# A change to a kernel

A Trainium2 kernel in raw Bass. Each change is traced through the code before it is run; then its result is given, and at the end why.

## The inputs

From the reference program:

~~~python
D_MODEL = 1024
BATCH = 1
SEQ = 512
DEPTH = 1
DEC_BATCH = 8
DEC_SEQ = 1
PAST_LEN = 1024
PAGE_SIZE = 128
MIX_WIDTH = D_MODEL
MLA_WIDTH = D_MODEL // 2
POOL_WIDTH = MIX_WIDTH - MLA_WIDTH
MLA_HEADS = 4
V_HEAD = MLA_WIDTH // MLA_HEADS
QK_NOPE = 128
QK_ROPE = 64
Q_LORA = 384
KV_LORA = 256
MLA_SCALE = (QK_NOPE + QK_ROPE) ** -0.5
Q_BLOCK = 128
POOL_WINDOWS = (2, 4, 8, 16)
POOL_GROUPS = len(POOL_WINDOWS)
POOL_GROUP_W = POOL_WIDTH // POOL_GROUPS
POOL_STATE = max(POOL_WINDOWS) - 1
N_MEM = 256
MEM_HEADS = 4
MEM_HEAD_DIM = D_MODEL // MEM_HEADS
MEM_SCALE = MEM_HEAD_DIM ** -0.5
D_FF = -(-8 * D_MODEL // (3 * 256)) * 256
IN_WIDTH = Q_LORA + KV_LORA + QK_ROPE + POOL_WIDTH
ROPE_THETA = 10000.0
EPS = 1e-6
kernel_name = "hymba_mla_pool_memxattn_step"
~~~

The reference program's inputs, by name, type and shape:

~~~text
x_prompt: float32 [1, 512, 1024]
x_sample: float32 [8, 1, 1024]
mem_prompt: float32 [1, 256, 1024]
cache_kv_latent: float32 [1, 80, 128, 256]
cache_k_rope: float32 [1, 80, 128, 64]
cache_pool: float32 [1, 8, 15, 512]
cache_mem_k: float32 [1, 8, 256, 4, 256]
cache_mem_v: float32 [1, 8, 256, 4, 256]
page_table: int32 [8, 8]
norm_mix: float32 [1, 1024]
w_in: float32 [1, 1024, 1216]
q_norm: float32 [1, 384]
w_uq: float32 [1, 384, 768]
kv_norm: float32 [1, 256]
w_uk: float32 [1, 256, 4, 128]
w_uv: float32 [1, 256, 4, 128]
w_pool: float32 [1, 4, 128, 128]
pool_scale: float32 [1, 512]
w_out: float32 [1, 1024, 1024]
norm_x: float32 [1, 1024]
mem_norm: float32 [1, 1024]
w_xq: float32 [1, 1024, 1024]
w_mk: float32 [1, 1024, 1024]
w_mv: float32 [1, 1024, 1024]
w_xo: float32 [1, 1024, 1024]
norm_ffn: float32 [1, 1024]
w_gate: float32 [1, 1024, 2816]
w_up: float32 [1, 1024, 2816]
w_down: float32 [1, 2816, 1024]
norm_final: float32 [1024]
~~~

## The kernel

This version passes the check below. Parts that the changes do not touch are left out, as marked.

~~~python
from contextlib import ExitStack
import numpy as np
import concourse.bass as bass
from concourse import mybir
F32 = mybir.dt.float32
F32R = mybir.dt.float32r
I32 = mybir.dt.int32
U32 = mybir.dt.uint32
ALU = mybir.AluOpType
ACT = mybir.ActivationFunctionType
AX = mybir.AxisListType.X
P = 128
D = 1024
KD = D // P
TP = 512
NB = 8
T = TP + NB
TH = T // 2
HALF = [(0, TH), (TH, T)]
PROMPT = [(0, TH), (TH, TP)]
# ... lines 21 to 43 left out
RING = 7
IN_TILES = [("ckv", 0), ("ckv", 1), ("krx",), ("up", 3), ("up", 2), ("up", 1), ("up", 0), ("cq", 0), ("cq", 1), ("cq", 2)]
S_IN = 0
S_UK = S_IN + 10
S_POOL = S_UK + 1
S_UQ = S_POOL + 1
S_UV = S_UQ + 3
S_OUT0 = S_UV + 1
# ... lines 52 to 57 stand in the diff
MEM_TILES = ([("mm", j) for j in range(4)] + [("mv", 0, i) for i in (0, 1)] + [("mm", 4), ("mm", 5)] +
             [("mv", 1, i) for i in (0, 1)] + [("mm", 6), ("mm", 7)] + [("mv", h, i) for h in (2, 3) for i in (0, 1)])
S_MEM = S_XQ + KD
S_XO = S_MEM + len(MEM_TILES)
S_FFN = S_XO + KD
# ... lines 63 to 75 left out
        self.at = {k: n for n, k in enumerate(keys)}
# ... lines 77 to 81 left out
def bank_order():
# ... lines 83 to 131 left out
    for m in range(KD):
        o += [("xq", m, f) for f in (0, 1)]
# ... lines 134 to 156 left out
def val_order():
# ... lines 158 to 176 left out
    for b in range(1, NB):
        if b in ADDED:
            o += [("xo1", ADDED[b], 0)]
        o += [("turned", b)]
    o += [("bias",), ("own_p",), ("spread_p",), ("xo1", 4, 0), ("rows",), ("xo1", 5, 0)]
    for n, m in enumerate(OUT_ORDER):
        o += [("xo1", m, f) for f in (0, 1) if f or m >= NFIRST]
# ... lines 184 to 199 left out
def split_order():
# ... lines 201 to 211 left out
    o += [("pv", NH - 1), ("ot",), ("uvs",)]
    for n, m in enumerate(OUT_ORDER):
        o += [("xo1", m, f) for f in (0, 1)]
        if n == MT_AT:
# ... lines 216 to 222 stand in the diff
    o += [("xo2", m, f) for m in range(KD) for f in (0, 1)]
    o += [("h", j, f) for j in range(NF) for f in (0, 1)]
# ... lines 225 to 231 stand in the diff
BY_REST = ("kn", "un", "v")
BY_LOW = ("ot", "py", "pt", "uvs", "mt", "xq", "mv", "cpt", "cpv", "cot")
BY_VALUE = {
    "ssq": lambda norm, *f: ("ms", norm) + f,
    "gain": lambda: ("gT",), "gain2": lambda: ("gT2",), "xs": lambda: ("xs1",), "bc": lambda: ("bc",), "bk": lambda: ("c", 1, 0), "cp": lambda: ("cpT",),
    "in": in_value, "qls": lambda: ("qls",),
    "o": lambda m, f: ("xo1", m, f), "xo": lambda m, f: ("xo2", m, f),
# ... lines 239 to 241 left out
def build(nc, a, consts, outs):
    (y_p, y_s, o_kvp, o_krp, o_poolp, o_mk, o_mv, o_kvs, o_krs, o_pools) = outs
    BANK, VAL, SPLIT = Order(bank_order()), Order(val_order()), Order(split_order())
    REST = Order(rest_order())
    ctx = ExitStack()
    with ctx:
        base = -(-nc.sbuf_base // 64) * 64
        RB = T * 4
        where = {"at": base}
        def take(n):
            at = where["at"]
            where["at"] = at + -(-n // 32) * 32
            assert where["at"] <= nc.sbuf_usable_end, where["at"]
            return at
        def at(name, shape, dt, offset):
            return nc.alloc_sbuf_tensor_at(name, [P] + shape, dt, offset=offset)
        def keep(name, shape, dt=F32):
            return at(name, shape, dt, take(4 * int(np.prod(shape))))
        xT = keep("xT", [KD, T])
        wraw = keep("wraw", [RAW, 1024])
# ... lines 262 to 268 stand in the diff
        row_in_page = small[:, 4 * 16:4 * 16 + 1]
        is_sample = small[:, 4 * 16 + 1:]
        ones = keep("ones", [P])
        fold = keep("fold", [SQ])
        gT = keep("gT", [64])
        o_rstd = where["at"]
# ... lines 275 to 277 left out
        sq = keep("sq", [TH])
        o_tmp = where["at"]
        tmp = keep("tmp", [4, TH])
# ... lines 281 to 307 left out
        g0 = where["at"]
        g1 = nc.sbuf_usable_end
        where["at"] = g0
# ... lines 311 to 316 left out
        o_keys = where["at"]
        kk = keep("kk", [TP], F32R)
        kl = keep("kl", [2, TP], F32R)
        o_wuk = where["at"]
# ... lines 321 to 363 left out
        o_pool = where["at"]
# ... lines 365 to 386 left out
        g_end = where["at"]
        where["at"] = g0
        q_hi = keep("q_hi", [KD, TP], F32R)
        q_lo = keep("q_lo", [KD, TP], F32R)
# ... lines 391 to 408 left out
        sqx = at("sqx", [TH], F32, o_tmp + 2048)
# ... lines 410 to 417 left out
        accx = at("accx", [T], F32, where["at"])
        Pv_pad = keep("Pv_pad", [NB * (VW + 1) + SQ])
        co_nat = keep("co_nat", [MD])
        qcs = keep("qcs", [KD, NB])
        q_by = [at(f"q_by{i}", [2, MD], F32, o) for i, o in enumerate((o_rstd + 2048, o_rstd + 4096, o_tmp, take(2048)))]
        q_rows = nc.dram_tensor("q_rows", [NH, NB, MD], F32, kind="Internal").ap()
        where["at"] = a0
        h_hi = keep("h_hi", [NF, T], F32R)
        h_lo = keep("h_lo", [NF, T], F32R)
        gate = keep("gate", [2, TH])
        sig = keep("sig", [2, TH])
        upv = keep("upv", [2, TH])
        hv = keep("hv", [2, TH])
# ... lines 431 to 436 left out
        ps = ctx.enter_context(nc.psum_tensor("ps", [P, 8, 512], F32))
        accO = ps[:, RING]
        accS = ps[:, RING, KVL:KVL + TPP * SQ]
        def sem(name):
            return ctx.enter_context(nc.semaphore(name))
        bank_full = [sem(f"bank_full{i}") for i in range(RING)]
        bank_free = [sem(f"bank_free{i}") for i in range(RING)]
# ... lines 444 to 448 left out
        rest_hi, rest_left, rest_lo = sem("rest_hi"), sem("rest_left"), sem("rest_lo")
# ... lines 450 to 463 left out
        fold_set = sem("fold_set")
        part_set = sem("part_set")
        folded = sem("folded")
        q_zero = sem("q_zero")
# ... lines 468 to 473 stand in the diff
        pv_done = sem("pv_done")
        inv_made = sem("inv_made")
        inv_placed = sem("inv_placed")
        pad_set = sem("pad_set")
# ... lines 478 to 483 left out
        s_summed = sem("s_summed")
        v_used = sem("v_used")
        vpad_set = sem("vpad_set")
        co_set = sem("co_set")
# ... lines 488 to 494 stand in the diff
        stored = sem("stored")
        kv_st = [sem(f"kv_st{i}") for i in (0, 1)]
        y_st = sem("y_st")
        g_row_in = sem("g_row_in")
# ... lines 499 to 508 left out
        def full(eng, key):
            n = BANK[key]
            eng.wait_ge(bank_full[n % RING], n // RING + 1)
            return ps[:, n % RING]
        own_frees = [0] * RING
        free_count = {}
        for n, key in enumerate(bank_order()):
            if key[0] not in BY_LOW + BY_REST and key[0] not in BY_VALUE and key[0] not in ("sc", "xt"):
                own_frees[n % RING] += 1
                free_count[key] = own_frees[n % RING]
        def copied(eng, c):
            if c % 2:
                eng.wait_ge(hi, SPLIT["x1", c] + 1)
            else:
                eng.wait_ge(val, VAL["x1", c] + 1)
# ... lines 524 to 529 stand in the diff
                eng.wait_ge(rest_lo, REST[key] + 1)
            elif key[0] in BY_VALUE:
                eng.wait_ge(val, VAL[BY_VALUE[key[0]](*key[1:])] + 1)
            elif key[0] == "sc":
                eng.wait_ge(part_set, key[1] + 1)
            else:
                eng.wait_ge(bank_free[BANK[key] % RING], free_count[key])
        def frees(ins, key):
            assert key in free_count
            ins.then_inc(bank_free[BANK[key] % RING], 1)
        w_in, w_uq, w_uv = a["w_in"][0], a["w_uq"][0], a["w_uv"][0]
        def columns(w, c0, k0=0, k1=KD, n=P):
# ... lines 542 to 546 left out
        for c0 in in_cols:
# ... lines 548 to 566 left out
        for key in MEM_TILES:
# ... lines 568 to 584 left out
        def used(eng, s):
            if s >= S_DOWN:
                m, part = divmod(s - S_DOWN, 3)
                if part == 2:
                    full(eng, ("d", m, 1))
                else:
                    eng.wait_ge(down_used, 2 * m + part + 1)
            elif s >= S_FFN:
                j, i = divmod(s - S_FFN, 2)
                full(eng, ("gu"[i], j, 1))
            elif s >= S_XO:
                full(eng, ("xo", s - S_XO, 1))
            elif s >= S_MEM:
                key = MEM_TILES[s - S_MEM]
                if key[0] == "mv" and key[2] == 0:
                    eng.wait_ge(mv_half, key[1] + 1)
                else:
                    full(eng, key[0:2])
            elif s >= S_XQ:
                full(eng, ("xq", s - S_XQ, 1))
            elif s >= S_OUT:
                full(eng, ("o", OUT_ORDER[s - S_OUT], 1))
            elif S_OUT0 <= s < S_UVS:
                full(eng, ("o", s - S_OUT0, 0))
            elif s >= S_UK:
                full(eng, {S_UQ: ("ur", 1, 1), S_UQ + 1: ("un", 1, 1), S_UQ + 2: ("un", 3, 1), S_UK: ("kn", NH - 1),
                           S_POOL: ("py", 0, 1), S_UV: ("v", 3), S_UVS: ("uvs",)}[s])
            else:
                full(eng, ("in", s - S_IN, 1))
# ... lines 614 to 616 left out
        def w(s, k, c0=0, n=P):
# ... lines 618 to 623 left out
        def spent(eng, g, i):
            eng.wait_ge(q_spent, 2 * g + i + 1)
        def cached(eng, n):
            eng.wait_ge((k_in + v_in)[n], 16)
# ... lines 628 to 630 left out
        def store_y(eng, t):
            n = rows_of(t)
            dst = y_p[0, t * P:(t + 1) * P, :] if t < 4 else y_s.rearrange("b t d -> (b t) d")
            eng.dma_start(dst, x_rows[0:n, t, :]).then_inc(y_st, 16)
        block = ctx.enter_context(nc.Block())
        @block.sync
        def _(sp):
# ... lines 638 to 644 left out
            sp.dma_start(ident[:, :], consts[:, 0:P]).then_inc(ident_in, 16)
# ... lines 646 to 673 left out
            for s in range(S_OUT + 3, S_XQ + 2):
# ... lines 675 to 678 left out
                elif s < S_OUT + 8:
                    load_kv(s - S_OUT - 5)
            full(sp, ("o", KD - 1, 1))
            for b in range(3, 7):
                load_kv(b)
                load_w(S_XQ + b - 1)
            for s in range(S_XQ + 6, S_MEM + 2):
                load_w(s)
            for i in range(2, len(MEM_TILES) + 2):
                load_w(S_MEM + i)
                if i == 3:
                    full(sp, ("xq", KD - 1, 1))
# ... lines 691 to 694 left out
                elif i in (9, 10, 11):
                    spent(sp, 8, 1)
                    load_kv(NB + i - 8)
                elif i in (12, 13):
                    full(sp, ("cs", 1, 1))
                    load_kv(NB + i - 8)
                elif i in (14, 15):
# ... lines 702 to 716 left out
        def _(gp):
# ... lines 718 to 806 left out
            for n, (h, i) in enumerate(units()):
# ... lines 808 to 813 left out
                elif i == 2:
                    gp.wait_ge(rest_left, REST["v", 3] + 1)
                else:
                    full(gp, ("rotq", 1, 1))
                gp.tensor_scalar(inv_diag[i][:, :], ident[:, :], stat[:, 3, i:i + 1], 0.0, ALU.mult, ALU.add).then_inc(inv_placed, 1)
# ... lines 819 to 825 left out
            gp.wait_ge(val, VAL["xo1", OUT_ORDER[-1], 1] + 1)
# ... lines 827 to 843 left out
        def _(act):
            splits = [0]
            def split_w(s):
# ... lines 847 to 851 left out
                for c0, c1 in pieces(s):
                    act.activation(whi[:, s % SPL, c0:c1], wraw[:, s % RAW, c0:c1], ACT.Copy).then_inc(w_hi, 1)
            def high(key, dst, src, scale=1.0):
                assert SPLIT[key] == splits[0], key
                splits[0] += 1
                act.activation(dst, src, ACT.Copy, scale=scale).then_inc(hi, 1)
# ... lines 858 to 908 left out
            def turned_weights():
# ... lines 910 to 912 left out
                act.activation(copies[:, :, :, :], ident[:, :].rearrange("p (k x) -> p k x", x=SQ).unsqueeze(2)
                               .to_broadcast([P, P // SQ, P // SQ, SQ]), ACT.Copy).then_inc(copies_made, 1)
                act.activation(ident_r[:, :], ident[:, :], ACT.Copy).then_inc(mask_made, 1)
                act.activation(mask_r[:, :], mask[:, :], ACT.Copy, scale=1e-8).then_inc(mask_made, 1)
                act.activation(minus_r[:, :], ident[:, :], ACT.Copy, scale=-1.0).then_inc(mask_made, 1)
            def gained(m):
                for f, (c0, c1) in enumerate(HALF):
                    after(("cq", m, f))
                    high(("cq", m, f), cqg_hi[:, m, c0:c1], cq[:, m, c0:c1], gain(G_Q + m))
            def pooled(g):
                act.wait_ge(pm_made, 4 - g)
                high(("pm", g), pm_hi[g], pm[(3 - g) % 2][:, :], 1.0 / WINDOWS[g])
            rests = [0]
            def rest_high(key, dst, src):
                assert REST[key] == rests[0]
                rests[0] += 1
                act.activation(dst, src, ACT.Copy).then_inc(rest_hi, 1)
            def rest_low(key, dst, src):
                act.wait_ge(rest_left, REST[key] + 1)
                act.activation(dst, src, ACT.Copy).then_inc(rest_lo, 1)
            def keys_high(h):
                rest_high(("kn", h), kn_hi[:, h, :], full(act, ("kn", h)))
            def keys_low(h):
                rest_low(("kn", h), kn_lo[:, h, :], full(act, ("kn", h)))
            def query_high(h, f):
                c0, c1 = PROMPT[f]
                b = full(act, ("un", h, f))
                if f:
                    act.activation(qs[:, h, :], b[:, TH - NB:TH], ACT.Copy).then_inc(qs_raw, 1)
                rest_high(("un", h, f), A_hi[:, h, c0:c1], b[:, 0:c1 - c0])
            def query_low(h, f):
                c0, c1 = PROMPT[f]
                rest_low(("un", h, f), A_lo[:, h, c0:c1], full(act, ("un", h, f))[:, 0:c1 - c0])
            def value_high(t):
                rest_high(("v", t), v_hi[:, t, :], full(act, ("v", t)))
            def value_low(t):
                rest_low(("v", t), v_lo[:, t, :], full(act, ("v", t)))
            def pool_out(g, f):
                c0, c1 = HALF[f]
                high(("py", g, f), A_hi[:, 4 + g, c0:c1], full(act, ("py", g, f))[:, 0:TH], gain(G_PS + g))
            def rotary_raw(p):
                for f, (c0, c1) in enumerate(HALF):
                    stage(("ur", p, f), qx[:, p, c0:c1], full(act, ("ur", p, f))[:, 0:TH])
            def rotary_high(g):
                for f, (c0, c1) in enumerate(PROMPT):
                    after(("qr", g, f))
                    act.activation(qr[0:RP, 2 * g, c0:c1], qx[0:RP, g, c0:c1], ACT.Copy)
                    high(("qr", g, f), qr[RP:P, 2 * g + 1, c0:c1], qx[RP:P, g, c0:c1])
            for m in range(10):
# ... lines 962 to 964 left out
                if m == 4:
                    for f, (c0, c1) in enumerate(PROMPT):
                        after(("kr", f))
                        high(("kr", f), kk[:, c0:c1], kr[:, c0:c1])
                    roots("nkv", n1)
                if m == 6:
                    for r in (0, 1):
                        after(("c", r, 0))
                        high(("c", r), cT_hi[:, r, :], cT[:, r, 0:TP])
# ... lines 974 to 1022 left out
            query_low(0, 0)
            query_high(1, 0)
            query_low(0, 1)
            rotary_high(0)
            query_high(1, 1)
            query_low(1, 0)
            split_w(S_OUT0)
            query_high(2, 0)
            query_low(1, 1)
            query_high(2, 1)
            query_low(2, 0)
            rotary_high(1)
            query_high(3, 0)
            query_low(2, 1)
            query_high(3, 1)
            query_low(3, 0)
            split_w(S_OUT0 + 1)
            value_high(0)
            query_low(3, 1)
# ... lines 1042 to 1046 left out
            def exps(n):
# ... lines 1048 to 1050 left out
                frees(act.activation(prob[i][:, :], b[:, 0:(i + 1) * P], ACT.Exp, bias=stat[:, 1, i:i + 1],
                                     scale=q_scale[:, i:i + 1], accum_out=stat[:, 2, i:i + 1]), ("s", h, i))
            def attended(h):
                act.wait_ge(pv_done, h + 1)
                high(("pv", h), A_hi[:, h, 0:TP], accO)
# ... lines 1056 to 1060 left out
            for i in range(P // SQ):
                group = slice(SQ * i, SQ * (i + 1))
                ins = act.activation(q_diag_by[group, :, i, :], x[group, 0:NK * NB * NH].rearrange("p (x h) -> p x h", h=NH), ACT.Copy)
# ... lines 1064 to 1067 left out
            for n, (h, i) in enumerate(us):
# ... lines 1069 to 1071 left out
                for k0, k1, r in most:
                    act.activation(PT_hi[h % 2][:, r, :], turned[:, k0:k1, :], ACT.Copy)
                high(("pt", h, i), PT_hi[h % 2][:, rows, :], turned[:, j0:j1, :])
# ... lines 1075 to 1082 left out
            for b in range(NB):
# ... lines 1084 to 1086 left out
                act.activation(S_part[b % 2][:, :], x[:, 0:TPP * SQ], ACT.Copy).then_inc(part_set, 1)
# ... lines 1088 to 1094 left out
            act.activation(S[:, :, :].rearrange("p j t -> p (j t)"), accS, ACT.Exp, bias=srow[:, 5:6], scale=MLA_SCALE,
                           accum_out=srow[:, 6:7]).then_inc(s_exp, 1)
            act.activation(srow[0:SQ, 8:9], srow[0:SQ, 7:8], ACT.Exp, bias=srow[0:SQ, 5:6], scale=MLA_SCALE).then_inc(s_exp, 1)
            high(("ot",), ols_hi[:, :, :, :], full(act, ("ot",))[:, 0:2 * SQ].rearrange("p (r b h) -> p r h b", r=2, b=NB))
            split_w(S_OUT)
            high(("uvs",), A_hi[:, 0:NH, TP:T], full(act, ("uvs",))[:, 0:NH * NB].rearrange("p (h b) -> p h b", h=NH))
            split_w(S_OUT + 1)
            for n, m in enumerate(OUT_ORDER):
# ... lines 1103 to 1107 left out
                for f, (c0, c1) in enumerate(HALF):
                    after(("xo1", m, f))
                    high(("xo1", m, f), B_hi[:, m, c0:c1], xT[:, m, c0:c1], gain(G_X + m))
                if n == MT_AT - 2:
                    roots("mem", mem_ss[:, 2:4])
                if n == MT_AT:
                    for k in range(4):
# ... lines 1115 to 1126 stand in the diff
                    roots("nx", rx[:, 0:4])
            stores = [0]
            def store(dst, h):
                i = stores[0] % 2
                stores[0] += 1
# ... lines 1132 to 1138 left out
            def key_tile(j):
# ... lines 1140 to 1148 left out
                high(("mm", j), mk_hi[:, j // 2 % 2, j % 2, :], kv_T[:, j % 4, :])
# ... lines 1150 to 1154 left out
            def value_tile(h):
# ... lines 1156 to 1160 left out
                act.activation(dst, b, ACT.Copy).then_inc(v_staged, 1)
# ... lines 1162 to 1165 left out
                high(("mv", h), mv_hi[:, h % 2, :, :], b)
                act.wait_ge(v_staged, h + 1)
                store(o_mv, h)
            def cexps(h):
# ... lines 1170 to 1172 left out
                for ip in (0, 1):
                    b = full(act, ("cs", h, ip))
                    for i in (0, 1):
                        c = 2 * ip + i
                        ins = act.activation(Pc[:, h % 2, ip, i, :], b[:, i * NMEM:(i + 1) * NMEM], ACT.Exp,
                                             bias=cstat[:, 1, h % 2, c:c + 1], scale=x_scale[:, 0, c:c + 1],
                                             accum_out=cstat[:, 2, h % 2, c:c + 1])
                    frees(ins, ("cs", h, ip))
            def turned(h):
                for mb in (0, 1):
# ... lines 1183 to 1187 left out
                    high(("cpt", h, mb), PTc_hi[:, mb, :], b)
            def mixed(h):
                if h < 2:
                    spent(act, 8, 1)
                else:
# ... lines 1193 to 1198 stand in the diff
                key_tile(j)
            split_next(("mv", 0, 0))
            cexps(0)
            key_rows(0)
# ... lines 1203 to 1205 left out
            act.activation(Pcs[:, :, :, :], Dc[:, :, :, :], ACT.Exp, scale=MEM_SCALE).then_inc(c_exp, 1)
# ... lines 1207 to 1226 left out
            act.activation(co_nat[:, :], accO[:, 0:MD], ACT.Copy).then_inc(co_set, 1)
            high(("cot",), by_chunk(A_hi), by_row(full(act, ("cot",))))
# ... lines 1229 to 1231 left out
            for m in range(KD):
                split_w(S_XO + m + 2)
                for f, (c0, c1) in enumerate(HALF):
                    after(("xo2", m, f))
                    high(("xo2", m, f), B_hi[:, m, c0:c1], xT[:, m, c0:c1], gain(G_FFN + m))
            for j in range(NF):
# ... lines 1238 to 1244 left out
                for f, (c0, c1) in enumerate(HALF):
                    after(("h", j, f))
                    high(("h", j, f), h_hi[:, j, c0:c1], hv[:, f, :])
# ... lines 1248 to 1267 left out
            for t in (1, 3):
                act.activation(x_rows[:, t, :], x_rows[:, t, :], ACT.Copy, scale=y_rstd[:, t:t + 1]).then_inc(y_act, 1)
# ... lines 1270 to 1273 left out
        def _(dve):
# ... lines 1275 to 1289 left out
            def rest(dst, src, high, g=None):
                if g is None:
                    return dve.tensor_tensor(dst, src, high.bitcast(F32), ALU.subtract)
                return dve.scalar_tensor_tensor(dst, src, g, high.bitcast(F32), ALU.mult, ALU.subtract)
            def low(key, dst, src, high, g=None):
# ... lines 1295 to 1297 left out
                rest(dst, src, high, g).then_inc(lo, 1)
# ... lines 1299 to 1304 left out
            def inverse_rms(norm, width, dst):
                for f, (c0, c1) in enumerate(HALF):
                    b = full(dve, ("ssq", norm, f))
                    value(("ms", norm, f), dve.tensor_scalar(dst[:, c0:c1], b[:, 0:TH], 1.0 / width, EPS, ALU.mult, ALU.add))
                dve.wait_ge(root, ROOTS.index(norm) + 1)
                step(dve.reciprocal(dst[:, :], dst[:, :]))
            def add_residual(key, out_key, m, f):
# ... lines 1312 to 1314 left out
                ins = dve.tensor_tensor(xT[:, m, c0:c1], b[:, 0:TH], xT[:, m, c0:c1], ALU.add)
                value(out_key, ins)
            def scaled(key, dst, r, f, out_key):
# ... lines 1318 to 1320 left out
                ins = dve.tensor_tensor(dst, b[:, 0:TH], r[:, c0:c1], ALU.mult)
# ... lines 1322 to 1325 left out
            dve.tensor_reduce(fold[:, :], ident[:, :].rearrange("p (g x) -> p x g", x=SQ), AX, ALU.add).then_inc(fold_set, 1)
# ... lines 1327 to 1359 left out
            for t in range(4):
                dve.tensor_scalar(n1_diag[:, t, :], ident[:, :], n1[:, t:t + 1], None, ALU.mult)
            value(("n1d",), dve.tensor_scalar(n1_diag_s[0:NB, :], ident[0:NB, 0:NB], n1[0:NB, 4:5], None, ALU.mult))
            def rope(x, dst, rot_key, f, out_key):
# ... lines 1364 to 1367 left out
                frees(dve.tensor_tensor(tmp[:, 1, :], b[:, 0:TH], rope_s[:, c0:c1], ALU.mult), rot_key)
                freed(dve, rot_key)
                value(out_key, dve.tensor_tensor(dst[:, c0:c1], tmp[:, 0, :], tmp[:, 1, :], ALU.add))
            def evicted(m):
                key = IN_TILES[m]
                for f, (c0, c1) in enumerate(HALF):
                    if key[0] == "cq":
                        dst = cq[:, key[1], c0:c1]
                    elif key[0] == "ckv":
                        dst = cT[:, key[1], c0:c1]
                    elif key[0] == "krx":
# ... lines 1379 to 1454 left out
            for g in (0, 1):
# ... lines 1456 to 1463 left out
                for f, (c0, c1) in enumerate(PROMPT):
# ... lines 1465 to 1505 left out
            def turn_first(part):
# ... lines 1507 to 1509 left out
                elif part == 1:
# ... lines 1511 to 1553 left out
            for b in range(1, NB):
                if b in ADDED:
                    add_residual(("o", ADDED[b], 0), ("xo1", ADDED[b], 0), ADDED[b], 0)
# ... lines 1557 to 1570 left out
            value(("own_p",), dve.tensor_scalar(diag[0:SQ, :], ident[0:SQ, 0:SQ], srow[0:SQ, 8:9], None, ALU.mult))
# ... lines 1572 to 1582 left out
            add_residual(("o", 4, 0), ("xo1", 4, 0), 4, 0)
# ... lines 1584 to 1589 left out
            add_residual(("o", 5, 0), ("xo1", 5, 0), 5, 0)
# ... lines 1591 to 1595 left out
            def residual_low(m, f):
                c0, c1 = HALF[f]
                low(("xo1", m, f), B_lo[:, m, c0:c1], xT[:, m, c0:c1], B_hi[:, m, c0:c1], gain(G_X + m))
            split_w(S_OUT + 1)
            for n, m in enumerate(OUT_ORDER):
                split_w(S_OUT + n + 2)
                for f in (0, 1):
                    if f or m >= NFIRST:
                        add_residual(("o", m, f), ("xo1", m, f), m, f)
# ... lines 1605 to 1641 left out
            for m in range(KD):
                split_w(S_XQ + m + 2)
                if m == 0:
                    b = full(dve, ("ssq", "nxs"))
                    step(dve.memset(rx[:, 4:5], 1.0))
# ... lines 1647 to 1653 stand in the diff
                        dve.tensor_copy(qcs[:, m, :], b[:, TH - NB:TH]).then_inc(qcs_set, 1)
                    low(("xq", m, f), q_lo[:, m, c0:c1], b[:, 0:c1 - c0], q_hi[:, m, c0:c1])
                if m == 6:
                    b = full(dve, ("ssq", "nx"))
                    value(("ms", "nx"), dve.tensor_scalar(rx[:, 0:4], b[:, 0:4], 1.0 / D, EPS, ALU.mult, ALU.add))
# ... lines 1659 to 1707 left out
            value(("cdiag",), dve.tensor_scalar(diag[0:NB * NH, :], ident[0:NB * NH, 0:NB * NH], top, None, ALU.mult))
# ... lines 1709 to 1755 left out
            for j in range(NF):
# ... lines 1757 to 1762 left out
                for f, (c0, c1) in enumerate(HALF):
                    b = full(dve, ("u", j, f))
                    settle()
                    ins = dve.tensor_tensor(upv[:, f, :], b[:, 0:TH], rstd[:, c0:c1], ALU.mult)
# ... lines 1767 to 1808 left out
        def _(pe):
            uses, order = [0], bank_order()
            def out(key):
                n = BANK[key]
                assert n == uses[0], key
                uses[0] += 1
                if n >= RING:
                    freed(pe, order[n - RING])
                return ps[:, n % RING]
            def filled(ins, key):
                ins.then_inc(bank_full[BANK[key] % RING], 1)
# ... lines 1820 to 1829 left out
            def tile(key, s, rights, c0=0, n=TH, last_low=None):
                b = out(key)
                for k, right in enumerate(rights):
                    if last_low and k == len(rights) - 1:
                        split(last_low)
                    ins = mm3(b[:, 0:n], w(s, k, c0), right, k == 0, k == len(rights) - 1)
                filled(ins, key)
                return ins
            def sum_squares(norm, order):
                for f, (c0, c1) in enumerate(HALF):
                    pe.wait_ge(sums, 2 * order + f + 1)
                    key = ("ssq", norm, f)
                    filled(pe.matmul(out(key)[:, 0:TH], ones[:, :], acc[:, c0:c1], start=True, stop=True), key)
# ... lines 1843 to 1845 left out
            def turn_x(t, c):
                return pe.transpose(xt[c][:, t * P:(t + 1) * P], x_nat[:, t, c * P:(c + 1) * P], ident[:, :])
# ... lines 1848 to 1954 left out
            held = {}
            def minus_high(key, high):
                pe.wait_ge(rest_hi, REST[key] + 1)
                pe.matmul(held[key], minus_r[:, :], high, start=False, stop=True, skip_group_check=True).then_inc(rest_left, 1)
# ... lines 1959 to 1996 left out
            def rotated(g):
                for f, (c0, c1) in enumerate(HALF):
                    freed(pe, ("ur", g, f))
                    filled(pe.matmul(out(("rotq", g, f))[:, 0:TH], perm[:, :], qx[:, g, c0:c1], start=True, stop=True),
                           ("rotq", g, f))
            before = []
            for h in range(NH):
# ... lines 2004 to 2007 left out
                for f, (c0, c1) in enumerate(PROMPT):
                    key = ("un", h, f)
                    b = out(key)
                    held[key] = b[:, 0:c1 - c0]
                    for k, right in enumerate(latent[f]):
                        ins = mm3(b[:, 0:TH], w(S_UQ + 1 + h // 2, k, h % 2 * P), right, k == 0, k == KQ - 1)
# ... lines 2014 to 2018 left out
            for t in range(4):
                b = out(("v", t))
                held["v", t] = b
# ... lines 2022 to 2052 left out
            def scores(h, i):
                if i == 0:
                    pe.wait_ge(rest_lo, REST["un", h, 1] + 1)
# ... lines 2056 to 2084 left out
            pe.wait_ge(rest_lo, REST["v", 3] + 1)
            def first_out(chunks):
                for k in chunks:
                    ins = mm3(b_first[:, 0:TH], w(S_OUT0, k), (A_hi[:, k, 0:TH], A_lo[:, k, 0:TH]), k == 4, k == NH - 1)
                return ins
            for n, (h, i) in enumerate(us):
# ... lines 2091 to 2103 left out
                elif n > len(us) - 3:
# ... lines 2105 to 2109 left out
            for r in (0, 1):
                ins = pe.transpose(b[0:SQ, r * P:(r + 1) * P], own_c[:, r].rearrange("p b h -> p (b h)"), ident[:, :])
            filled(ins, ("own",))
            def past_scores(b):
                bank = out(("sc", b))
                after(("turned", b))
                for k in range(NK):
# ... lines 2117 to 2119 left out
                    ins = pe.matmul(bank[strip, 0:TPP * SQ].rearrange("p (j t) -> p j t", j=TPP), q_diag[:, c:c + SQ], x,
                                    start=(k < 4), stop=(k + 4 >= NK), skip_group_check=True)
                filled(ins, ("sc", b))
            def fold_scores(b):
                pe.wait_ge(part_set, b + 1)
                c = SQ - NH - NH * b
                pe.matmul(accS, place[:, c:c + P], S_part[b % 2][:, :], start=(b == 0), stop=(b == NB - 1),
                          skip_group_check=True).then_inc(folded, 1)
# ... lines 2128 to 2133 left out
            def out_first(m):
                weights(S_OUT0 + m)
                tile(("o", m, 0), S_OUT0 + m, A(0, TH))
# ... lines 2137 to 2146 left out
            pe.matmul(accO[0:SQ, 0:KVL], diag[0:SQ, :], own_nat[0:SQ, :], start=True, stop=False, skip_group_check=True)
            after(("spread_p",))
            for b in range(NB):
                for j in range(TPP):
                    c = b * TPP * SQ + j * SQ
                    strip = slice(j % 4 * SQ, (j % 4 + 1) * SQ)
                    ins = pe.matmul(accO[strip, 0:KVL], P_pad[:, c:c + SQ], past_c[b][:, j, :],
                                    start=(b == 0 and 0 < j < 4), stop=(b == NB - 1 and j >= 4), skip_group_check=True)
# ... lines 2155 to 2157 left out
            def last_first(k0, k1):
                for k in range(k0, k1):
                    ins = mm3(b5[:, 0:TH], w(S_OUT0 + 5, k), (A_hi[:, k, 0:TH], A_lo[:, k, 0:TH]), k == 0, k == KD - 1)
# ... lines 2161 to 2175 left out
            B = lambda c0, c1: [(B_hi[:, k, c0:c1], B_lo[:, k, c0:c1]) for k in range(KD)]
            for n, m in enumerate(OUT_ORDER):
# ... lines 2178 to 2183 left out
                if n == MT_AT:
                    after(("memn",))
                    for k in range(4):
                        b = out(("mt", k))
                        for c in (0, 1):
                            for t in (0, 1):
# ... lines 2190 to 2198 stand in the diff
            for m in range(KD):
                weights(S_XQ + m)
# ... lines 2201 to 2207 stand in the diff
                    filled(pe.matmul(b[0:NB, 0:1], s_acc[:, :], ones[:, 0:1], start=True, stop=True), ("ssq", "nxs"))
                if m in (2, 4, 6):
                    query_rows(m // 2 - 1)
                if m == 6:
# ... lines 2212 to 2220 left out
            def key_rows(h):
                b = out(("mn", h))
                for i in (0, 1):
                    freed(pe, ("mm", 2 * h + i))
                    for t in (0, 1):
                        ins = pe.transpose(b[:, (2 * t + i) * P:(2 * t + i + 1) * P],
                                           kv_T[:, (2 * h + i) % 4, t * P:(t + 1) * P], ident[:, :])
                filled(ins, ("mn", h))
            def value_tile(h):
                b = out(("mv", h))
                for i in (0, 1):
                    s = S_MEM + MEM_TILES.index(("mv", h, i))
                    weights(s)
                    for t in (0, 1):
                        rows = slice(t * P, (t + 1) * P)
                        for k in range(4):
# ... lines 2237 to 2239 left out
                            pe.matmul(dst, left[0], right[0], start=first, stop=False, skip_group_check=True)
                            pe.matmul(dst, left[0], right[1], start=False, stop=False, skip_group_check=True)
                            ins = pe.matmul(dst, left[1], right[0], start=False, stop=last, skip_group_check=True)
                    if i == 0:
                        ins.then_inc(mv_half, 1)
# ... lines 2245 to 2250 stand in the diff
                        q = slice((2 * ip + i) * P, (2 * ip + i + 1) * P)
                        for dc in (0, 1):
                            c = 2 * h + dc
                            ins = mm3(b[:, i * NMEM:(i + 1) * NMEM], (q_hi[:, c, q], q_lo[:, c, q]),
                                      (mk_hi[:, h % 2, dc, :], mk_lo[:, h % 2, dc, :]), dc == 0, dc == 1)
                    filled(ins, ("cs", h, ip))
            def turned(h):
                after(("cpn", h))
                for mb in (0, 1):
                    b = out(("cpt", h, mb))
                    for i in range(4):
                        ins = pe.transpose(b[:, i * P:(i + 1) * P], Pc[:, h % 2, i // 2, i % 2, mb * P:(mb + 1) * P], ident[:, :])
# ... lines 2263 to 2273 left out
            def cached_values(b):
# ... lines 2275 to 2277 left out
                for m2 in (0, 1):
                    for h in range(NH):
                        c = b * VW + (m2 * NH + h) * NB
                        ins = pe.matmul(accO[h * SQ:(h + 1) * SQ, 0:MD], Pv_pad[:, c:c + SQ], values_b[:, m2, h * MD:(h + 1) * MD],
                                        start=(b == 0 and m2 == 0), stop=(b == NB - 1 and m2 == 1), skip_group_check=True)
# ... lines 2283 to 2288 stand in the diff
            mem_scores(0)
            key_rows(0)
            value_tile(0)
            b = out(("cmxt",))
            after(("cmx",))
            filled(pe.transpose(b[0:NB * NH, 0:P], cols[:, 3].rearrange("p b h -> p (b h)"), ident[:, :]), ("cmxt",))
# ... lines 2295 to 2331 left out
            def first_cross(k0, k1):
                for k in range(k0, k1):
                    ins = mm3(b0_[:, 0:TH], w(S_XO, k), (A_hi[:, k, 0:TH], A_lo[:, k, 0:TH]), k == 0, k == KD - 1)
# ... lines 2335 to 2338 left out
            for d in (0, 1):
                ins = pe.transpose(b[:, d * P:(d + 1) * P], co_nat[:, d * P:(d + 1) * P], ident[:, :])
# ... lines 2341 to 2349 left out
            for j in range(NF):
                for i, key in enumerate(("g", "u")):
                    s = S_FFN + 2 * j + i
                    weights(s)
                    for f, (c0, c1) in enumerate(HALF):
# ... lines 2355 to 2357 left out
                        ins = tile((key, j, f), s, B(c0, c1), last_low=("xo2", KD - 1, f) if first else None)
                    if first:
                        sum_squares("nf", 3)
            def turn_rows(key, t, chunks):
                n, c = rows_of(t), t * P
                b = out(key)
                for i, m in enumerate(chunks):
                    ins = pe.transpose(b[0:n, i * P:(i + 1) * P], xT[:, m, c:c + n], ident[:, :])
                filled(ins, key)
            for m in range(KD):
                b = [out(("d", m, f)) for f in (0, 1)]
                for part, (k0, k1) in enumerate(DPART):
                    s = S_DOWN + 3 * m + part
                    weights(s)
                    for f, (c0, c1) in enumerate(HALF):
                        if m == 0 and part == 2:
                            split(("h", NF - 1, f))
                        elif m == 0:
                            split(("h", k1 - 1, f))
                        for k in range(k0, k1):
                            ins = mm3(b[f][:, 0:TH], w(s, k - k0), (h_hi[:, k, c0:c1], h_lo[:, k, c0:c1]), k == 0, k == NF - 1)
# ... lines 2379 to 2392 left out
            for t in range(4):
                ins = pe.transpose(b[:, t * P:(t + 1) * P], xT[:, KD - 1, t * P:(t + 1) * P], ident[:, :])
            filled(ins, ("z", 0))
            b = out(("z", 1))
            filled(pe.transpose(b[0:NB, 0:P], xT[:, KD - 1, TP:T], ident[:, :]), ("z", 1))
            assert uses[0] == len(BANK.at)
# ... lines 2399 to 2404 left out
def constants():
# ... lines 2406 to 2410 left out
    mask = np.where(k <= q, f(0), f(BIG))
# ... lines 2412 to 2440 left out
~~~

## The check

Each version is built for the chip and then run in the instruction-level simulator with its race detector on. The run must end, and the outputs must be finite and agree with the reference within bounds. A version can fail by a data race, a semaphore race, a deadlock, NaN or inf, wrong values, a read of memory that it has not written, or a refusal by the build. The simulator fills memory that was never written with NaN and refuses most reads of bytes that still belong to an earlier tile.

## Change 1, to the kernel above

~~~diff
--- before.py
+++ after.py
@@ -52,6 +52,7 @@
 NFIRST = 6
 OUT_ORDER = [6, 0, 1, 2, 3, 4, 5, 7]
 MT_AT = 6
+M_REST = 3
 S_UVS = S_OUT0 + NFIRST
 S_OUT = S_UVS + 1
 S_XQ = S_OUT + KD
@@ -216,7 +217,7 @@
             o += [("mt", k) for k in range(4)]
     def pair(key, h):
         return [(key, h, 0), (key, h, 1)]
-    o += [("xq", m, f) for m in range(KD) for f in (0, 1)]
+    o += [("xq", m, f) for m in range(M_REST) for f in (0, 1)]
     o += [("mm", j) for j in range(4)] + [("mv", 0), ("mm", 4), ("mm", 5)] + pair("cpt", 0) + [("mv", 1)] + pair("cpv", 0)
     o += [("mm", 6), ("mm", 7)] + pair("cpt", 1) + [("mv", 2)] + pair("cpv", 1) + pair("cpt", 2) + [("mv", 3)]
     o += pair("cpv", 2) + pair("cpt", 3) + [("cot",)] + pair("cpv", 3)
@@ -225,7 +226,7 @@
     return o
 def rest_order():
     return ([("kn", h) for h in range(NH)] + [("un", h, f) for h in range(NH) for f in (0, 1)] +
-            [("v", t) for t in range(4)])
+            [("v", t) for t in range(4)] + [("xq", m, f) for m in range(M_REST, KD) for f in (0, 1)])
 ROOTS = ["n1", "nkv", "nq", "mem", "nxs", "nx", "nf", "nz"]
 def in_value(m, f):
     return IN_TILES[m] + (f,)
@@ -262,7 +263,9 @@
         whi = keep("whi", [SPL, 1024], F32R)
         wlo = keep("wlo", [SPL, 1024], F32R)
         ident = keep("ident", [P])
+        o_perm = where["at"]
         perm = keep("perm", [P])
+        minus_x = at("minus_x", [P], F32R, o_perm)
         mask = keep("mask", [P])
         small = keep("small", [4 * 16 + 1 + NB])
         rcnt = small[:, 0:4 * 16].rearrange("p (g n) -> p g n", g=4)
@@ -468,6 +471,7 @@
         q_built = sem("q_built")
         wuk_turned = sem("wuk_turned")
         mask_made = sem("mask_made")
+        minus_made = sem("minus_made")
         qrs_set = sem("qrs_set")
         qs_raw = sem("qs_raw")
         copies_made = sem("copies_made")
@@ -488,7 +492,7 @@
         mem_sq = sem("mem_sq")
         s_exp, c_exp = sem("s_exp"), sem("c_exp")
         sig_set = sem("sig_set")
-        qcs_set = sem("qcs_set")
+        qcs_set, qcs_late = sem("qcs_set"), sem("qcs_late")
         q_out = [sem(f"q_out{h}") for h in range(NH)]
         q_in = [sem(f"q_in{i}") for i in range(QBUF)]
         q_spent = sem("q_spent")
@@ -524,6 +528,8 @@
         def freed(eng, key):
             if key[0] == "xt":
                 copied(eng, key[1])
+            elif key[0] == "xq" and key[1] >= M_REST:
+                eng.wait_ge(rest_lo, REST[key] + 1)
             elif key[0] in BY_LOW:
                 eng.wait_ge(lo, SPLIT[key] + 1)
             elif key[0] in BY_REST:
@@ -1115,12 +1121,24 @@
                         b = full(act, ("mt", k))
                         act.activation(mT_hi[:, 2 * k, :], b[:, 0:NMEM], ACT.Copy, scale=gain(G_MEM + 2 * k))
                         high(("mt", k), mT_hi[:, 2 * k + 1, :], b[:, NMEM:2 * NMEM], gain(G_MEM + 2 * k + 1))
+            def query_low(m, f):
+                c0, c1 = PROMPT[f]
+                rest_low(("xq", m, f), q_lo[:, m, c0:c1], full(act, ("xq", m, f))[:, 0:c1 - c0])
+            act.activation(minus_x[:, :], ident[:, :], ACT.Copy, scale=-1.0).then_inc(minus_made, 1)
             for m in range(KD):
                 split_w(S_XQ + m + 2)
                 if m == 0:
                     roots("nxs", rx[:, 4:5])
                 for f, (c0, c1) in enumerate(PROMPT):
-                    high(("xq", m, f), q_hi[:, m, c0:c1], full(act, ("xq", m, f))[:, 0:c1 - c0])
+                    b = full(act, ("xq", m, f))
+                    if m < M_REST:
+                        high(("xq", m, f), q_hi[:, m, c0:c1], b[:, 0:c1 - c0])
+                        continue
+                    if f:
+                        act.activation(qcs[:, m, :], b[:, TH - NB:TH], ACT.Copy).then_inc(qcs_late, 1)
+                    rest_high(("xq", m, f), q_hi[:, m, c0:c1], b[:, 0:c1 - c0])
+                    if m > M_REST or f:
+                        query_low(*((m, 0) if f else (m - 1, 1)))
                 if m in (2, 4, 6):
                     query_rows(m // 2 - 1)
                 if m == 6:
@@ -1193,6 +1211,7 @@
                     act.wait_ge(v_used, 4)
                 for dc in (0, 1):
                     high(("cpv", h, dc), A_hi[:, 2 * h + dc, 0:TP], full(act, ("cpv", h, dc)))
+            query_low(KD - 1, 1)
             key_tile(0)
             query_rows(3)
             for j in (1, 2, 3):
@@ -1647,7 +1666,7 @@
                     value(("ms", "nxs"), dve.tensor_scalar(rx[0:NB, 4:5], b[0:NB, 0:1], 1.0 / D, EPS, ALU.mult, ALU.add))
                     dve.wait_ge(root, ROOTS.index("nxs") + 1)
                     value(("rx",), dve.reciprocal(rx[:, 4:5], rx[:, 4:5]))
-                for f, (c0, c1) in enumerate(PROMPT):
+                for f, (c0, c1) in enumerate(PROMPT if m < M_REST else []):
                     b = full(dve, ("xq", m, f))
                     dve.wait_ge(hi, SPLIT["xq", m, f] + 1)
                     if f:
@@ -2190,9 +2209,16 @@
                                 ins = pe.transpose(b[:, (2 * c + t) * P:(2 * c + t + 1) * P],
                                                    m_nat[:, t, (2 * k + c) * P:(2 * k + c + 1) * P], ident[:, :])
                         filled(ins, ("mt", k))
+            def minus_queries(m, f):
+                c0, c1 = PROMPT[f]
+                pe.wait_ge(rest_hi, REST["xq", m, f] + 1)
+                pe.matmul(held["xq", m, f], minus_x[:, :], q_hi[:, m, c0:c1], start=False, stop=True,
+                          skip_group_check=True).then_inc(rest_left, 1)
             def query_rows(h):
                 b = out(("qt", h))
-                pe.wait_ge(qcs_set, 2 * h + 2)
+                pe.wait_ge(qcs_set, min(2 * h + 2, M_REST))
+                if 2 * h + 2 > M_REST:
+                    pe.wait_ge(qcs_late, 2 * h + 2 - M_REST)
                 for i in (0, 1):
                     ins = pe.transpose(b[0:NB, i * P:(i + 1) * P], qcs[:, 2 * h + i, :], ident[:, :])
                 filled(ins, ("qt", h))
@@ -2201,7 +2227,13 @@
                 for f, (c0, c1) in enumerate(HALF):
                     if m == 0:
                         split(("xo1", OUT_ORDER[KD - 2], f))
-                    ins = tile(("xq", m, f), S_XQ + m, B(c0, c1), last_low=("xo1", KD - 1, f) if m == 0 else None)
+                    tile(("xq", m, f), S_XQ + m, B(c0, c1), last_low=("xo1", KD - 1, f) if m == 0 else None)
+                    if m >= M_REST:
+                        held["xq", m, f] = ps[:, BANK["xq", m, f] % RING, 0:PROMPT[f][1] - PROMPT[f][0]]
+                    if (m, f) == (M_REST, 0):
+                        pe.wait_ge(minus_made, 1)
+                    elif m >= M_REST:
+                        minus_queries(*((m, 0) if f else (m - 1, 1)))
                 if m == 0:
                     b = out(("ssq", "nxs"))
                     pe.wait_ge(s_summed, 1)
@@ -2245,6 +2277,8 @@
                 filled(ins, ("mv", h))
             def mem_scores(h):
                 split(("mm", 2 * h + 1))
+                if 2 * h + 1 >= M_REST:
+                    pe.wait_ge(rest_lo, REST["xq", 2 * h + 1, 1] + 1)
                 for ip in (0, 1):
                     b = out(("cs", h, ip))
                     for i in (0, 1):
@@ -2283,6 +2317,7 @@
                 ins.then_inc(v_used, 1)
             split(("mt", 3))
             key_tile(0)
+            minus_queries(KD - 1, 1)
             query_rows(3)
             for j in (1, 2, 3):
                 key_tile(j)
~~~

### Trace

1. The hunks, in order.
- `M_REST = 3`: a constant.
- `split_order`: `("xq", m, f)` is kept only for m = 0..2, 6 keys instead of 16.
- `rest_order`: 10 keys, `("xq", 3..7, f)`, are appended after `("v", t)`.
- `minus_x`: F32R, [P, P], laid over `perm` at `o_perm`; no space is added.
- Two semaphores: `minus_made` and `qcs_late`.
- `freed`: xq with m >= 3 waits `rest_lo`.
- ACT: a new `query_low`, a write of `minus_x`, and xq for m >= 3 through `rest_high`/`query_low`, with `qcs` written on ACT; `query_low(KD - 1, 1)` stands before `key_tile(0)`.
- DVE: its xq loop is empty for m >= 3.
- PE: `minus_queries`, split waits in `query_rows`, `held` entries in the xq loop, a `rest_lo` wait in `mem_scores`, and `minus_queries(KD - 1, 1)` after `key_tile(0)`.

2. Order tables. `rest_order` held 4 `kn`, 8 `un` and 4 `v`, so 16; `("xq", 3, 0)` is 16 and `("xq", 7, 1)` is 25. On ACT the `rest_high` calls run (3,0), (3,1), (4,0) ... (7,1), so `assert REST[key] == rests[0]` holds if all 16 earlier keys have been taken, and they come from the `kn`/`un`/`v` helpers before the attention. `high` on ACT for xq is taken 6 times (m < 3), then `("mm", 0)` follows, as in `split_order`. DVE's `low` is likewise called only for m < 3. Consistent.

3. Does the second `def query_low(m, f)` break the first one? Both are locals of one ACT function. All printed calls for `un` run before the second `def` executes, and the later calls mean xq. Closed by execution order.

4. `minus_x` over `perm`. The printed reader of `perm` is PE, `perm[:, :]` in `rotated(g)`. ACT writes `minus_x` after `full(act, ("mt", k))`, k up to 3. The `mt` transposes come after `rotated` on PE, and the Trainium skill's TensorE page says matmuls start and complete in program order, so a full `mt` bank means the `perm` reads are over. The constant's load came before those reads. `perm` is F32 of 128 columns, 512 bytes; `minus_x` is F32R of 128, the same 512, so no neighbour is touched. PE's first read of `minus_x`, `minus_queries(3, 0)`, follows `pe.wait_ge(minus_made, 1)` at (3, 0). No later read of `perm` is printed. Ordered.

5. Handshake, first trips.
- PE: tile(3,0), wait `minus_made`; tile(3,1), then `minus_queries(3, 0)` waits `rest_hi` >= 17.
- ACT: full(3,0), `rest_high` brings 17; at f = 0, m = 3 the test `m > M_REST or f` is false. Then full(3,1), the `qcs` copy, `rest_high` brings 18, and `query_low(3, 0)` waits `rest_left` >= 17, which PE gives after tile(3,1).
- Next, ACT m = 4, f = 0: `rest_high(4, 0)` brings 19, then `query_low(3, 1)` waits 18; PE gives it after tile(4,0), which needs weights `S_XQ + 4`, split by ACT at m = 2.
Middle trip, m = 6: ACT does `rest_high(6, 1)` and then `query_low(6, 0)`; PE gives that after tile(6,1). `query_rows(2)` on PE waits `qcs_set` >= 3 and `qcs_late` >= 3, which are m = 3, 4, 5, all past. Last: `query_low(6, 1)` at (7,0), `query_low(7, 0)` at (7,1), then `query_low(7, 1)`, fed by PE's `minus_queries(7, 1)` after `key_tile(0)`.
The increments of `rest_left` and `rest_lo` are in REST order, each from one engine.

6. Can `key_tile(0)` on PE block ACT's `query_low(7, 1)`? It needs `split(("mt", 3))`, its weight tile and a bank. The weight split `S_MEM` is S_XQ + 8, done by ACT at m = 6 and by DVE at m = 6. For the bank, the printed PE order gives, from xq(3,0) as 0: xq3 0-1, xq4 2-3, qt1 4, xq5 5-6, xq6 7-8, qt2 9, `nx` 10 (from its place at m = 6), xq7 11-12, mm0 13, qt3 14. With RING = 7, mm0 needs number 6, xq(5,1), freed by `query_low(5, 1)` at ACT's (6,0). qt3 needs 7, xq(6,0), done at (6,1). xq(7,1), number 12, needs 5, xq(5,0), done at (5,1). xq(6,1) needs xq(3,1), done at (4,0). No cycle. The exact order of the bank list is partly left out, but a shift of one place leaves the same slack, except near the last key, and `minus_queries(7, 1)` needs no new bank.

7. Is the held bank still intact when the -1 product is added? `tile` ended with stop over 260 columns; the bank is not handed out until `rest_lo`, so no other start clears its bits. The PSUM page of the Trainium skill says a matmul without the first flag adds where the bit is set, and columns 0:260 or 0:252 were all written by `tile`. The result is q - q_hi. `minus_x` is -1 on the diagonal, exact in F32R, and `q_hi` is already F32R; both operands of the matmul are F32R in SBUF and the output is PSUM F32, so it is legal.

8. Bank conflict: ACT reads the bank for `qcs` and `q_hi`, while PE writes it only after `rest_hi`, whose carrier is the last of those reads; the PSUM page calls ACT's queue strict FIFO. ACT then reads again only after `rest_left`, carried by the matmul itself. DVE no longer reads banks with m >= 3. Nothing overlaps.

9. `qcs`. DVE writes m = 0, 1, 2, so `qcs_set` ends at 3; ACT writes m = 3..7, so `qcs_late` ends at 5. h = 0 waits set 2; h = 1 set 3 and late 1 (m = 3); h = 2 late 3 (m = 5); h = 3 late 5 (m = 7). Columns `TH - NB:TH` at f = 1 are tokens 512..519, and the -1 product for f = 1 touches only 0:252. Exact counts.

10. ACT now makes the first writes to parts of `q_lo` and `qcs` that DVE made before; did DVE's waits protect the earlier tenants of those bytes? ACT's first such write follows full(xq, 3, 1). That tile needs weights `S_XQ + 3`, whose low half DVE makes at m = 1, after all of DVE's m = 0 trip and everything before it. So ACT inherits every wait DVE had met before its own first `qcs` write. After that DVE met only `full` of xq and ACT's `hi`, both known to ACT. Closed for what is printed.

11. Readers of `q_hi`/`q_lo`. `mem_scores(0)` uses c = 0, 1, under the old split order, since `split(("mm", 1))` lies after xq in `split_order`. h = 1 uses c = 2 (old) and 3, with `rest_lo` >= REST(3,1) + 1; h = 2 and 3 wait (5,1) and (7,1). `rest_lo` comes after `rest_hi` on ACT, so it covers `q_hi` also. `mem_scores` is the only reader printed besides `minus_queries`.

12. Waits that went away with the DVE block: `full(dve, ("xq", m, f))` and the `hi` waits for m >= 3. DVE still waits `full(dve, ("ssq", "nx"))` at m = 6. Whether a left-out DVE or GpSimd line leaned on the removed waits cannot be read; no printed line does. In PE the dropped `ins =` before `tile` has no printed use.

13. Weighing. The riskiest new access is ACT's write of `q_lo[:, 3, ...]` and `qcs` into a shared region, closed by the low weight split `S_XQ + 3` at DVE's m = 1. Second is `minus_x` on `perm`, closed by the `mt` bank wait. Counts, bank reuse and accumulation bits hold. The version is forecast to pass, with the remaining doubt in unseen lines that may have used the removed DVE waits.

Verdict before the run: it passes the check (chance of passing: 87 in 100).

### Result

The version passed the check. It also gave the right result on a Trainium2 chip.

## Why change 1 passed

A near version failed with a semaphore race:

~~~text
SemaphoreRace: Activation (I-1631) increments semaphore 201:qcs_set from 4 to 5 and is not ordered after PE (I-7130)'s wait for it >= 4, which can be met by DVE (I-3404) (incremented it to 3) and also by this update: on hardware the wait may pass after either.
~~~

From that version to this one:

~~~diff
--- before.py
+++ after.py
@@ -493,5 +493,5 @@
         s_exp, c_exp = sem("s_exp"), sem("c_exp")
         sig_set = sem("sig_set")
-        qcs_set = sem("qcs_set")
+        qcs_set, qcs_late = sem("qcs_set"), sem("qcs_late")
         q_out = [sem(f"q_out{h}") for h in range(NH)]
         q_in = [sem(f"q_in{i}") for i in range(QBUF)]
@@ -1136,5 +1136,5 @@
                         continue
                     if f:
-                        act.activation(qcs[:, m, :], b[:, TH - NB:TH], ACT.Copy).then_inc(qcs_set, 1)
+                        act.activation(qcs[:, m, :], b[:, TH - NB:TH], ACT.Copy).then_inc(qcs_late, 1)
                     rest_high(("xq", m, f), q_hi[:, m, c0:c1], b[:, 0:c1 - c0])
                     if m > M_REST or f:
@@ -2217,5 +2217,7 @@
             def query_rows(h):
                 b = out(("qt", h))
-                pe.wait_ge(qcs_set, 2 * h + 2)
+                pe.wait_ge(qcs_set, min(2 * h + 2, M_REST))
+                if 2 * h + 2 > M_REST:
+                    pe.wait_ge(qcs_late, 2 * h + 2 - M_REST)
                 for i in (0, 1):
                     ins = pe.transpose(b[0:NB, i * P:(i + 1) * P], qcs[:, 2 * h + i, :], ident[:, :])
~~~

The weakest place is the count behind `query_rows`, because `qcs` is now written by two engines: DVE for m = 0, 1, 2 and ACT for m = 3 to 7. In the near version both incremented `qcs_set`, and the second query head waited for 4.

Nothing printed orders DVE's m = 2 copy before ACT's m = 4 copy: tile m = 4 needs weights `S_XQ + 4`, which DVE splits before that copy. Four could therefore be DVE's three plus ACT's first, or DVE's two plus ACT's two. In the second case PE would transpose `qcs[:, 2, :]` before DVE's m = 2 copy had signalled. The message names this: ACT takes `qcs_set` from 4 to 5, unordered after PE's wait for 4, which DVE's update to 3 and this one can each meet.

Here ACT increments `qcs_late`, and PE waits `min(2 * h + 2, M_REST)` on `qcs_set` and `2 * h + 2 - M_REST` on `qcs_late`. Each semaphore has one incrementing engine, so each value names one set of copies: for h = 1, `qcs_set` 3 (m = 0, 1, 2) and `qcs_late` 1 (m = 3). The rule, for increments of 1 and a `>=` wait like this one, is that an increment which the wait did not count must be ordered after that wait or after the increments that it counted; the message reports one that is not ordered after the wait. The near version on a chip: not run.

The trace in hindsight. Step 9 carries the deciding counts, 3 and 5, each from one engine, but does not ask why one shared count would fail; step 13 ranks other places above it.

Step 11 is false in "`mem_scores` is the only reader printed besides `minus_queries`": DVE's `low(("xq", m, f), ...)` also reads `q_hi` for m < 3, after its `hi` wait.

Step 10 is false in "After that DVE met only `full` of xq and ACT's `hi`": the printed `full(dve, ("ssq", "nx"))` follows at m = 6, too late to affect ACT's first write at m = 3.

Steps 6, 10 and 12 leaned on left-out lines (bank order, `split_w`, removed DVE waits). The pass shows no fault from them in that run.

To carry over. When part of a loop's work moves to a second engine, check every semaphore the loop increments: if both engines count on one, ask whether a wait's value can be reached by a different mix of their increments, and give each engine its own count where it can.
